# A change to a kernel

A Trainium2 kernel in raw Bass. Each change is traced through the code before it is run; then its result is given, and at the end why.

## The inputs

From the reference program:

~~~python
D_MODEL = 1024
BATCH = 1
SEQ = 1024
DEPTH = 1
DEC_BATCH = 1
DEC_SEQ = 64
PAST_LEN = 512
CHUNK = 64
D_CONV = 1024
CONV_W = 3
N_HEADS = 16
N_KV_HEADS = 4
HEAD_DIM = 64
GQA_GROUP = N_HEADS // N_KV_HEADS
WINDOW = 128
WINDOW_CHUNKS = WINDOW // CHUNK
ROPE_THETA = 10000.0
ATTN_SCALE = HEAD_DIM ** -0.5
N_EXPERTS = 64
TOP_K = 8
N_EXPERT_GROUPS = 8
TOPK_GROUPS = 4
D_EXPERT = 256
D_SHARED = 256
ROUTED_SCALE = 2.5
DISPATCH_BLOCK = 128
EPS = 1e-6
Q_DIM = N_HEADS * HEAD_DIM
KV_DIM = N_KV_HEADS * HEAD_DIM
SPLITS = (D_CONV, D_CONV, D_CONV, Q_DIM, KV_DIM, KV_DIM, D_MODEL, D_MODEL)
D_IN = sum(SPLITS)
kernel_name = 'hybrid_stream_conv_swa_moe_step'
_drawn_inputs = setup_inputs
def setup_inputs(seed: int = 0) -> dict:
    key = jax.random.key(seed)
    ks = jax.random.split(key, 24)
    def nrm(k, shape, s):
        return jax.random.normal(k, shape, jnp.float32) * s
    L = DEPTH
    return {
        'x_prompt': nrm(ks[0], (BATCH, SEQ, D_MODEL), 1.0),
        'x_sample': nrm(ks[1], (DEC_BATCH, DEC_SEQ, D_MODEL), 1.0),
        'cache_k': nrm(ks[2], (L, DEC_BATCH, WINDOW, N_KV_HEADS, HEAD_DIM), 1.0),
        'cache_v': nrm(ks[3], (L, DEC_BATCH, WINDOW, N_KV_HEADS, HEAD_DIM), 1.0),
        'state_conv': nrm(ks[4], (L, DEC_BATCH, CONV_W - 1, D_CONV), 1.0),
        'c_prompt': nrm(ks[5], (BATCH, D_MODEL), 1.0),
        'c_sample': nrm(ks[6], (DEC_BATCH, D_MODEL), 1.0),
        'w_ada': nrm(ks[7], (L, D_MODEL, 6 * D_MODEL), 0.5 * D_MODEL ** -0.5),
        'b_ada': nrm(ks[8], (L, 6 * D_MODEL), 0.02),
        'w_in': nrm(ks[9], (L, D_MODEL, D_IN), D_MODEL ** -0.5),
        'w_conv': nrm(ks[10], (L, CONV_W, D_CONV), CONV_W ** -0.5),
        'w_conv_out': nrm(ks[11], (L, D_CONV, D_MODEL), D_CONV ** -0.5),
        'w_attn_o': nrm(ks[12], (L, Q_DIM, D_MODEL), Q_DIM ** -0.5),
        'attn_sinks': nrm(ks[13], (L, N_HEADS), 0.5),
        'w_mix_out': nrm(ks[14], (L, D_MODEL, D_MODEL), D_MODEL ** -0.5),
        'w_router': nrm(ks[15], (L, D_MODEL, N_EXPERTS), D_MODEL ** -0.5),
        'router_bias': nrm(ks[16], (L, N_EXPERTS), 0.01),
        'w_exp_gate': nrm(ks[17], (L, N_EXPERTS, D_MODEL, D_EXPERT), D_MODEL ** -0.5),
        'w_exp_up': nrm(ks[18], (L, N_EXPERTS, D_MODEL, D_EXPERT), D_MODEL ** -0.5),
        'w_exp_down': nrm(ks[19], (L, N_EXPERTS, D_EXPERT, D_MODEL), D_EXPERT ** -0.5),
        'w_sh_gate': nrm(ks[20], (L, D_MODEL, D_SHARED), D_MODEL ** -0.5),
        'w_sh_up': nrm(ks[21], (L, D_MODEL, D_SHARED), D_MODEL ** -0.5),
        'w_sh_down': nrm(ks[22], (L, D_SHARED, D_MODEL), D_SHARED ** -0.5),
        'final_gain': 1.0 + nrm(ks[23], (D_MODEL,), 0.02),
    }
def setup_inputs(seed=0):
    import zlib
    import numpy as np
    out = dict(_drawn_inputs(seed))
    spreads = {}
    factors = {'attn_sinks': 8.0, 'final_gain': 2.904}
    for name, (base, spread) in spreads.items():
        noise = np.random.default_rng([zlib.crc32(name.encode()), seed]).standard_normal(out[name].shape)
        drawn = base * np.exp(spread * noise) if base else spread * noise
        out[name] = __import__('jax').numpy.asarray(drawn.astype(out[name].dtype))
    for name, factor in factors.items():
        out[name] = (out[name] * factor).astype(out[name].dtype)
    return out
~~~

## The kernel

This version passes the check below. Parts that the changes do not touch are left out, as marked.

~~~python
import numpy as np
import concourse.bass as bass
from concourse import mybir
from contextlib import ExitStack
F32 = mybir.dt.float32
F32R = mybir.dt.float32r
BF16 = mybir.dt.bfloat16
I32 = mybir.dt.int32
ALU = mybir.AluOpType
ACT = mybir.ActivationFunctionType
AX = mybir.AxisListType
P = 128
D = 1024
KT = D // P
SEQ = 1024
# ... lines 16 to 19 left out
CHUNK = 64
WINDOW = 128
NQ, NKV, HD = 16, 4, 64
HALF = HD // 2
SCALE = HD ** -0.5
# ... lines 25 to 29 left out
KVD = NKV * HD
# ... lines 31 to 53 left out
def constants():
# ... lines 55 to 71 left out
    for at, f in ((C_COS, np.cos), (C_SIN, np.sin)):
        c[:, at:at + NT * HALF] = f(ang).reshape(NT, P, HALF).transpose(1, 0, 2).reshape(P, -1)
# ... lines 74 to 85 left out
class Program:
    def __init__(self, nc, I, O):
        self.nc, self.I, self.O = nc, I, O
# ... lines 89 to 100 left out
    def kept_sem(self, name):
        return self.top.enter_context(self.nc.semaphore(name))
# ... lines 103 to 109 left out
    def sb(self, name, shape, dt=F32):
        cm = self.nc.sbuf_tensor(name, shape, dt)
        t = cm.__enter__()
        self.live[name] = cm
        return t
# ... lines 115 to 122 left out
    def load_ahead(self, sp, src, cols, sem):
        sp.dma_start(self.w_ahead[:, :, :], src[:, cols].rearrange("(k p) n -> p k n", p=P)).then_inc(sem, 16)
# ... lines 125 to 127 left out
    def build(self):
        nc = self.nc
        self.live = {}
        with self.top:
            self.con = self.sb("con", [P, C_END])
            self.ident = self.con[:, C_ID:C_ID + P]
            self.modcol = self.sb("modcol", [P, 2, 16])
            self.mod_rows = nc.dram_tensor("mod_rows", (96, P), F32, kind="Internal").ap()
# ... lines 136 to 158 left out
            self.oT = early_late[:, 0:KT * TOK].rearrange("p (k n) -> p k n", k=KT)
# ... lines 160 to 164 left out
            self.qT = self.cT[:, :, :].rearrange("p k n -> p (k n)").rearrange("p (n h q) -> p n h q", n=17, q=CHUNK)
# ... lines 166 to 172 left out
            self.kT = self.sb("kT", [P, NKV, SEQ + WINDOW + DEC])
            self.V2 = self.sb("V2", [P, 19, KVD])
# ... lines 175 to 178 left out
            self.free("V2", "kT")
# ... lines 180 to 182 left out
            self.branch("at", C_GA, "w_attn_o", self.oT, self.oT_hi, self.oT_lo)
# ... lines 184 to 195 left out
    def x_rows(self, t):
        return self.I["x_prompt"][0, t * P:(t + 1) * P, :] if t < NT - 1 else self.I["x_sample"][0]
    def front(self):
        nc, I = self.nc, self.I
        S = self.sem
# ... lines 201 to 208 left out
        proj, rot_done, roped, q_t, q_ev, v_ev, kc, kst, vst = map(
            S, ("qkv_proj", "qkv_read", "qkv_roped", "qkv_t", "qkv_ev", "qkv_v_ev", "kcache", "k_tail", "v_tail"))
        w_in = I["w_in"][0]
        w_ada = I["w_ada"][0].rearrange("(p k) n -> k p n", k=KT)
        hT, mod = self.hT, self.modcol
        kT, qT, V2 = self.kT, self.qT, self.V2
        cos = self.con[:, C_COS:C_COS + NT * HALF].rearrange("p (t h) -> p t h", h=HALF)
        sin = self.con[:, C_SIN:C_SIN + NT * HALF].rearrange("p (t h) -> p t h", h=HALF)
        with ExitStack() as st:
            sb = lambda n, s, d=F32: st.enter_context(nc.sbuf_tensor(n, s, d))
            ps = lambda n, s, d=F32: st.enter_context(nc.psum_tensor(n, s, d))
# ... lines 220 to 230 left out
            kc_ld = sb("kc_ld", [P, NKV, 2, HD])
            kkeep = sb("kkeep", [P, 2, KVD])
            vkeep = sb("vkeep", [P, 2, KVD])
            pm = ps("pm", [P, 512])
            pcol = ps("pcol", [P, 512])
            npt = ps("n1_pt", [P, 2, 512])
            pp = [ps(f"qk_pp{i}", [P, 512]) for i in range(2)]
            pt = [ps(f"qk_pt{i}", [P, 4, P]) for i in range(2)]
# ... lines 239 to 242 left out
            with nc.Block() as block:
                @block.sync
                def _(sp):
                    self.clear_old(sp)
                    def step(s):
                        rnd, k = divmod(s, KT)
                        if s >= 4:
                            sp.wait_ge(ada_step, s - 3)
                        sp.dma_start(ring[:, s % 4, :], w_ada[k][:, rnd * 2048:(rnd + 1) * 2048]).then_inc(w_ring[s % 4], 16)
                    def projection(cb):
                        sp.dma_start(w[:, cb % 2], w_in[:, C_Q + cb * 512:C_Q + (cb + 1) * 512]
                                     .rearrange("(k p) n -> p k n", p=P)).then_inc(w_loaded[cb % 2], 16)
                    for g, c in enumerate(("c_prompt", "c_sample")):
                        sp.dma_start(c_ld[:, g, :], I[c][0].rearrange("(p k) -> p k", k=KT)).then_inc(c_loaded, 16)
                    for s in range(KT):
                        step(s)
                    projection(0)
                    for s in range(KT, KT + 4):
                        step(s)
                    projection(1)
                    for s in range(KT + 4, NSTEP - 2):
                        step(s)
                    sp.wait_ge(proj, NT)
                    projection(2)
                    for s in range(NSTEP - 2, NSTEP):
                        step(s)
# ... lines 269 to 275 stand in the diff
                        sp.dma_start(O[o][0, 0, 0:keep].rearrange("w h d -> w (h d)"),
                                     I[c][0, 0, DEC:WINDOW].rearrange("w h d -> w (h d)")).then_inc(self.stored, 16)
                    sp.wait_ge(row_done, 3)
                    rows = self.mod_rows.rearrange("(g r c j) p -> c g r (j p)", g=2, r=3, c=4)
                    for c in range(4):
                        sp.dma_start(rows[c], mrow[32 * c:32 * c + 2, :, :]).then_inc(mod_stored, 16)
                    sp.wait_ge(kst, 2)
                    sp.wait_ge(vst, 2)
                    for g, (ok, ov) in enumerate((("prompt_k", "prompt_v"), ("sample_k", "sample_v"))):
                        a, b = (0, P) if g == 0 else (keep, WINDOW)
                        sp.dma_start(O[ok][0, 0, a:b].rearrange("w h d -> w (h d)"), kkeep[0:b - a, g, :]).then_inc(self.stored, 16)
# ... lines 287 to 293 stand in the diff
                    for t in range(NT):
                        R = rows_of(t)
                        if t == 2:
                            pool.wait_ge(ada_step, KT - 2)
                        if t >= 3:
                            pool.wait_ge(xn_ready, t - 2)
                        pool.dma_start(x[:R, t % 3, :], self.x_rows(t)).then_inc(x_loaded[t % 3], 16)
                    pool.wait_ge(ada_step, NSTEP)
                    for t in range(NT):
                        R = rows_of(t)
                        pool.wait_ge(ev_a, t + 1)
                        pool.wait_ge(ev_v, t + 1)
                        pool.tensor_copy(self.h_hi[:, :, t * P:t * P + R], hT[:, :, t * P:t * P + R]).then_inc(h_hi_done, 1)
                @block.tensor
                def _(pe):
                    def step(s):
                        rnd, k = divmod(s, KT)
                        pe.wait_ge(w_ring[s % 4], 16 * (s // 4 + 1))
                        if rnd and k == 0:
                            pe.wait_ge(row_done, rnd)
                        for c in range(4):
                            last = pe.matmul(pm[32 * c:32 * c + 32, :], cT[:, k, :], ring[:, s % 4, c * 512:(c + 1) * 512],
                                             start=(k == 0), stop=(k == KT - 1))
                        last.then_inc(ada_step, 1)
                    def tile(t):
# ... lines 319 to 323 left out
                        for k in range(KT):
                            last = pe.transpose(npt[:, k // 4, (k % 4) * P:(k % 4) * P + R],
                                                xn[:R, t % 2, k * P:(k + 1) * P], self.ident[:R, :R])
                        last.then_inc(xt, 1)
                    def transposes(u):
# ... lines 329 to 333 left out
                        for j in range(4):
                            last = pe.transpose(pt[u % 2][:, j, 0:R], rot[:R, u % 2, j * P:(j + 1) * P], self.ident[:R, :R])
# ... lines 336 to 341 left out
                    for j in range(4):
                        last = pe.transpose(pcol[:, j * P:(j + 1) * P], mrow[:, 0, j * P:(j + 1) * P], self.ident)
                    last.then_inc(mod_t, 1)
                    tile(0)
                    tile(1)
                    for u, (cb, t) in enumerate(units):
                        R = rows_of(t)
                        if t == 0:
                            pe.wait_ge(w_loaded[cb % 2], 16 * (cb // 2 + 1))
                        if u < NT:
                            pe.wait_ge(ev_a, u + 1)
                            pe.wait_ge(ev_v, u + 1)
                        if u >= 2:
                            pe.wait_ge(rot_done, u - 1)
                            if units[u - 2][0] == 2:
                                pe.wait_ge(v_ev, u - 2 - 2 * NT + 1)
                        for k in range(KT):
                            last = pe.matmul(pp[u % 2][:R, :], hT[:, k, t * P:t * P + R], w[:, cb % 2, k, :],
                                             start=(k == 0), stop=(k == KT - 1))
                        last.then_inc(proj, 1)
                        if u + 2 < NT:
                            tile(u + 2)
                        if u:
                            transposes(u - 1)
                        if u in LATER:
# ... lines 367 to 373 stand in the diff
                    last.then_inc(q_t, 1)
                @block.vector
                def _(dve):
                    link = self.link_of(dve, "dve")
                    def norm(t):
                        R = rows_of(t)
                        dve.wait_ge(sq, t + 1)
                        dve.tensor_scalar(m[:R, t:t + 1], ss[:R, t:t + 1], 1.0 / D, EPS, ALU.mult, ALU.add).then_inc(ms, 1)
                        dve.wait_ge(rt, t + 1)
                        link(dve.reciprocal(ri[:R, t:t + 1], r[:R, t:t + 1]))
                        if t >= 2:
                            dve.wait_ge(xt, t - 1)
                        dve.tensor_scalar(xn[:R, t % 2, :], x[:R, t % 3, :], ri[:R, t:t + 1], None,
                                          ALU.mult).then_inc(xn_ready, 1)
                    def evac(t):
                        g = int(t == NT - 1)
                        R = rows_of(t)
                        dve.wait_ge(xt, t + 1)
                        for k in range(4, 8):
                            last = dve.tensor_scalar(hT[:, k, t * P:t * P + R], npt[:, 1, (k - 4) * P:(k - 4) * P + R],
                                                     mod[:, g, 8 * SC1 + k:8 * SC1 + k + 1],
                                                     mod[:, g, 8 * SH1 + k:8 * SH1 + k + 1], ALU.mult, ALU.add)
                        last.then_inc(ev_v, 1)
                    def row(rnd):
# ... lines 398 to 400 left out
                    def rope(u):
# ... lines 402 to 407 left out
                        halves = lambda v: v[:R, 0:nh * HD].rearrange("p (h s d) -> p h s d", s=2, d=HALF)
# ... lines 409 to 411 left out
                        for half in range(2):
                            dve.tensor_tensor(tc[:, :, half, :], src[:, :, half, :], c, ALU.mult)
                            last = dve.tensor_tensor(ts[:, :, half, :], src[:, :, 1 - half, :], s, ALU.mult)
                        link(last)
                        dve.sem_inc(rot_done, 1)
                        for half, sign in enumerate((ALU.subtract, ALU.add)):
                            if cb < 2:
                                dst = halves(rot[:, u % 2, :])[:, :, half, :]
                                a, b = tc[:, :, half, :], ts[:, :, half, :]
                            else:
                                dst = rot[:R, u % 2, :].rearrange("p (h w s d) -> p h w s d", w=2, s=2, d=HALF)[:, :, :, half, :]
                                a, b = (v[:, :, half, :].unsqueeze(2).to_broadcast([R, nh, 2, HALF]) for v in (tc, ts))
# ... lines 424 to 426 left out
                        if cb == 2 and t >= NT - 2:
                            dve.tensor_copy(kkeep[:R, t - NT + 2, :].rearrange("p (h d) -> p h d", d=HD),
                                            rot[:R, u % 2, :].rearrange("p (h w d) -> p h w d", w=2, d=HD)[:, :, 0, :]).then_inc(kst, 1)
                    def split_h(t):
                        v = slice(t * P, t * P + rows_of(t))
# ... lines 432 to 447 left out
                    cols = pcol[:, :].rearrange("p (j c x) -> p c j x", c=4, x=32)
                    for g in range(2):
                        last = dve.tensor_copy(mod[:, g, :].rearrange("p (c j) -> p c j", c=4), cols[:, :, :, g])
# ... lines 451 to 467 left out
                    for h in range(2):
                        half = slice(h * CHUNK, (h + 1) * CHUNK)
                        by_set = self.sinks[half, 16:16 + NQ].rearrange("q (f g h p) -> q f p g h", f=2, g=2, h=2)[:, :, :, :, h]
                        last = dve.tensor_copy(self.sinks[half, 0:8].rearrange("q (f p g) -> q f p g", f=2, p=2), by_set)
# ... lines 472 to 474 left out
                def _(act):
                    act.wait_ge(m_zeroed, 1)
                    bias = I["b_ada"][0].rearrange("(r c n) -> c r n", r=3, c=4)
                    for c in range(4):
                        act.dma_start(mrow[32 * c:32 * c + 2, :, :], bias[c].partition_broadcast(2)).then_inc(b_loaded, 16)
                    act.dma_start(self.con[:, :], I["con"]).then_inc(self.loaded_con, 16)
# ... lines 481 to 483 left out
                    def norm(t):
                        R = rows_of(t)
                        act.wait_ge(x_loaded[t % 3], 16 * (t // 3 + 1))
                        link(act.activation(junk[:R, :], x[:R, t % 3, :], ACT.Square, accum_out=ss[:R, t:t + 1]))
                        act.sem_inc(sq, 1)
                        act.wait_ge(ms, t + 1)
                        act.activation(r[:R, t:t + 1], m[:R, t:t + 1], ACT.Sqrt).then_inc(rt, 1)
                    def evac(t):
                        g = int(t == NT - 1)
                        R = rows_of(t)
                        act.wait_ge(xt, t + 1)
                        for k in range(4):
                            last = act.activation(hT[:, k, t * P:t * P + R], npt[:, 0, k * P:k * P + R],
                                                  ACT.Identity, bias=mod[:, g, 8 * SH1 + k:8 * SH1 + k + 1],
                                                  scale=mod[:, g, 8 * SC1 + k:8 * SC1 + k + 1])
                        last.then_inc(ev_a, 1)
                    def values(u):
                        cb, t = units[u]
                        R = rows_of(t)
                        act.wait_ge(rot_done, u + 1)
                        v = pp[u % 2][:R, KVD:2 * KVD]
                        if t >= NT - 2:
                            act.copy(vkeep[:R, t - NT + 2, :], v).then_inc(vst, 1)
                        if t < NT - 1:
# ... lines 508 to 515 stand in the diff
                        cb, t = units[u]
                        R = rows_of(t)
                        act.wait_ge(q_t, u + 1)
                        if cb < 2:
                            for c in range(R // CHUNK):
                                last = act.copy(qT[:, 2 * t + c, cb * 4:cb * 4 + 4, :], pt[u % 2][:, :, c * CHUNK:(c + 1) * CHUNK])
                        else:
                            at = t * P if t < NT - 1 else SEQ + WINDOW
                            last = act.copy(kT[:, :, at:at + R], pt[u % 2][:, :, 0:R])
                        last.then_inc(q_ev, 1)
                    norm(0)
                    norm(1)
                    act.wait_ge(mod_col, 1)
                    for t in range(2):
                        evac(t)
                        norm(t + 2)
                    for u, (cb, t) in enumerate(units):
                        if cb == 2:
                            values(u)
                        if u + 2 < NT:
                            evac(u + 2)
                        if u + 4 < NT:
                            norm(u + 4)
                        if u:
                            heads(u - 1)
                    heads(NU - 1)
                    act.wait_ge(q_t, NU + 1)
                    act.copy(kT[:, :, SEQ:SEQ + WINDOW], pt[NU % 2][:, :, :]).then_inc(q_ev, 1)
    def attention(self):
        nc, I = self.nc, self.I
        S = self.sem
        zero_set, zeroed = S("zero_set"), S("sums_zeroed")
        sc_done, mx, sexp, pn, t1d, ev, od, oev = map(
            S, ("at_scores", "at_max", "at_exp", "at_probs", "at_t", "at_ev",
                "at_o", "at_oev"))
        self.branch_w = {"at": self.kept_sem("mg_at_w"), "cv": self.kept_sem("mg_cv_w")}
        kT, qT, V2, oT = self.kT, self.qT, self.V2, self.oT
        units = [(n, hf) for n in range(17) for hf in range(2)]
        def keys(n):
            if n == 16:
                return SEQ, WINDOW, DEC, 16, 18
            if n == 0:
                return 0, CHUNK, 0, 0, None
            if n == 1:
                return 0, P, 0, 0, None
            return (n - 2) * CHUNK, P, CHUNK, n - 2, n
        with ExitStack() as st:
            sb = lambda n, s, d=F32: st.enter_context(nc.sbuf_tensor(n, s, d))
            ps = lambda n, s, d=F32: st.enter_context(nc.psum_tensor(n, s, d))
            sink, nsink = self.sinks[:, 0:8], self.sinks[:, 8:16]
            zero = sb("zero", [P, 256])
            m = sb("at_m", [P, 2, 4])
            nm = sb("at_nm", [P, 2, 4])
            ds_ = sb("at_ds", [P, 2, 4])
            es = sb("at_es", [P, 2, 4])
            rs = sb("at_rs", [P, 2, 4])
            z = sb("at_z", [P, 2, 4])
# ... lines 573 to 583 stand in the diff
                    self.clear_old(sp)
                    self.load_ahead(sp, I["w_in"][0], slice(C_GA, C_GA + P), self.branch_w["at"])
                    sp.wait_ge(zero_set, 1)
                    for t in range(NT):
                        R = rows_of(t)
                        sp.dma_start(self.sum_rows[t * P:t * P + R, :].rearrange("r (a n) -> r a n", n=256),
                                     zero[:R, :].unsqueeze(1).to_broadcast([R, D // 256, 256])).then_inc(zeroed, 16)
                    sp.wait_ge(zeroed, 16 * NT)
                @block.gpsimd
                def _(pool):
                    pool.memset(zero[:, :], 0.0).then_inc(zero_set, 1)
                @block.tensor
                def _(pe):
                    def scores(u):
                        n, hf = units[u]
                        ks, a, b, _, _ = keys(n)
                        if u >= 2:
                            pe.wait_ge(sexp, u - 1)
                        for i in (0, 2, 1, 3):
                            half, g = slice(i // 2 * HD, i // 2 * HD + HD), hf * 2 + i % 2
                            last = pe.matmul(sc[u % 2][:, i // 2, (i % 2) * 192:(i % 2) * 192 + a + b],
                                             qT[half, n, 2 * g:2 * g + 2, :], kT[half, g, ks:ks + a + b],
                                             start=True, stop=True)
                        last.then_inc(sc_done, 1)
                    def transposes(u):
                        n, hf = units[u]
                        _, a, b, _, _ = keys(n)
                        pe.wait_ge(pn, u + 1)
# ... lines 612 to 635 stand in the diff
                    for u in range(len(units)):
                        if u + 2 < len(units):
                            scores(u + 2)
                        transposes(u)
                        if u:
                            values(u - 1)
                    values(len(units) - 1)
                @block.vector
                def _(dve):
                    link = self.link_of(dve, "dve")
                    def head(u):
                        n, hf = units[u]
                        _, a, b, _, _ = keys(n)
                        b2 = u % 2
                        dve.wait_ge(sc_done, u + 1)
                        v = sc[b2][:, :, 0:384].rearrange("p b (a k) -> p b a k", a=2)[:, :, :, 0:a + b]
                        link(dve.tensor_reduce(m[:, b2, :].rearrange("p (b a) -> p b a", b=2), v, AX.X, ALU.max))
                        link(dve.scalar_tensor_tensor(nm[:, b2, :], m[:, b2, :], -SCALE, nsink[:, hf * 4:hf * 4 + 4], ALU.mult, ALU.min))
                        dve.tensor_tensor(ds_[:, b2, :], sink[:, hf * 4:hf * 4 + 4], nm[:, b2, :], ALU.add).then_inc(mx, 1)
                    def tail(u):
                        n, hf = units[u]
                        _, a, b, _, _ = keys(n)
                        b2 = u % 2
                        dve.wait_ge(sexp, u + 1)
                        link(dve.tensor_tensor(z[:, b2, :], rs[:, b2, :], es[:, b2, :], ALU.add))
                        link(dve.reciprocal(rz[:, b2, :], z[:, b2, :]))
                        dve.tensor_tensor(pr[:, b2, :, 0:a + b], pr[:, b2, :, 0:a + b],
# ... lines 663 to 665 left out
                    for u in range(len(units)):
                        tail(u)
                        if u + 2 < len(units):
                            head(u + 2)
                @block.scalar
                def _(act):
                    link = self.link_of(act, "act")
                    def exps(u):
                        n, hf = units[u]
                        _, a, b, _, _ = keys(n)
                        b2 = u % 2
                        act.wait_ge(mx, u + 1)
                        if u >= 2:
                            act.wait_ge(t1d, u - 1)
                        act.activation(es[:, b2, :], ds_[:, b2, :], ACT.Exp)
                        for i in range(4):
                            last = act.activation(pr[:, b2, i, 0:a + b], sc[b2][:, i // 2, (i % 2) * 192:(i % 2) * 192 + a + b],
                                                  ACT.Exp, bias=nm[:, b2, i:i + 1], scale=SCALE, accum_out=rs[:, b2, i:i + 1])
                        last.then_inc(sexp, 1)
                    def evac(u):
                        n, hf = units[u]
                        _, a, b, _, _ = keys(n)
                        act.wait_ge(t1d, u + 1)
                        if u >= 2:
# ... lines 690 to 710 stand in the diff
        S = self.sem
        LEN = SEQ + DEC + 4
        w_in = I["w_in"][0]
        w_loaded = [self.conv_w, S("cv_w1"), S("cv_w2")]
        small = self.conv_small
        job, c_read, x_read, b_read, st_t, st_ev, tail_ready, tail_t, tail_ev = map(
            S, ("cv_job", "cv_c_read", "cv_x_read", "cv_b_read", "cv_state_t", "cv_state_ev",
                "cv_tail_ready", "cv_tail_t", "cv_tail_ev"))
        w_hi, w_lo = S("cv_w_hi"), S("cv_w_lo")
        cT = self.cT
        h = (self.h_hi, self.h_lo)
        PASSES = ((0, 0), (0, 1), (1, 0))
        with ExitStack() as st:
            sb = lambda n, s, d=F32: st.enter_context(nc.sbuf_tensor(n, s, d))
            ps = lambda n, s, d=F32: st.enter_context(nc.psum_tensor(n, s, d))
            piece = lambda i: self.cv_room[:, i * D:(i + 1) * D].rearrange("p (k n) -> p k n", k=KT)
            w = [self.w_ahead, piece(0), piece(1)]
            wp = [[self.cv_split[:, 2 * i + j, :].rearrange("p (k n) -> p k n", k=KT) for j in range(2)] for i in range(3)]
            rows, trow = self.cv_small[0:40, 0, :], self.cv_small[0:32, 1, :]
            wst = sb("cv_wst", [P, 40])
            cb = [sb(f"cv_c{i}", [P, TOK]) for i in range(2)]
            u = [sb(f"cv_u{i}", [P, LEN]) for i in range(2)]
            acc = sb("cv_acc", [P, LEN - 2])
            tail = sb("cv_tail", [P, 32])
            ph = [ps(f"cv_ph{i}", [P, 4, 512]) for i in range(2)]
            COLS = (C_C, C_X, C_B)
            def pieces(half):
                p = ph[half]
# ... lines 739 to 742 left out
            with nc.Block() as block:
                @block.sync
                def _(sp):
                    self.clear_old(sp)
                    def load(i, jj):
                        at = COLS[jj % 3] + jj // 3 * P
                        cols = slice(at, at + P) if isinstance(i, int) and i == 0 else bass.ds(i * 256 + at, P)
                        sp.dma_start(w[jj % 3][:, :, :], w_in[:, cols].rearrange("(k p) n -> p k n", p=P)).then_inc(w_loaded[jj % 3], 16)
# ... lines 751 to 760 left out
                    self.load_ahead(sp, w_in, slice(C_GC, C_GC + P), self.branch_w["cv"])
# ... lines 762 to 766 left out
                def _(pe):
                    pe.wait_ge(small, 32)
                    pe.transpose(ph[0][:, 0, 0:40], rows[:, :], self.ident[0:40, 0:40]).then_inc(st_t, 1)
# ... lines 770 to 787 left out
                    pe.transpose(ph[0][0:32, 0, 0:P], tail[:, :], self.ident).then_inc(tail_t, 1)
                @block.scalar
                def _(act):
                    def split(i, jj):
                        act.wait_ge(w_loaded[jj % 3], i * 32 + (jj // 3 * 16 + 16))
                        act.copy(wp[jj % 3][0][:, :, :], w[jj % 3][:, :, :]).then_inc(w_hi, 1)
                    def step(i, last):
                        for jj in range(6):
                            s = jj // 3
                            act.wait_ge(job, i * 6 + (jj + 1))
                            if jj % 3 == 0:
                                act.wait_ge(x_read, i * 2 + (s + 1))
                                act.copy(cb[s][:, :].rearrange("p (c n) -> p c n", n=CH), ph[(3 * s) % 2][:, :, 0:CH]).then_inc(c_read, 1)
# ... lines 801 to 809 left out
                    act.copy(trow[:, :], ph[0][0:32, 0, 0:P]).then_inc(tail_ev, 1)
                @block.vector
                def _(dve):
# ... lines 813 to 829 left out
                    def step(i, last_step):
# ... lines 831 to 835 left out
                        for s in range(2):
# ... lines 837 to 843 left out
                            for at, pv, a, b in pieces((3 * s + 1) % 2):
                                last = dve.tensor_tensor(cut(u[s][:, at + 2:at + 2 + b - a], b - a), cut(cb[s][:, a:b], b - a), pv, ALU.mult)
# ... lines 846 to 853 left out
                            for g, at in enumerate((SEQ, SEQ + DEC + 2)):
                                link(dve.tensor_copy(tail[:, g * 16:g * 16 + 16].rearrange("p (j k) -> p j k", k=KT)[:, :, bass.ds(m, 1)].rearrange("p j k -> p (j k)"),
                                                u[s][:, at:at + 2]))
                            dve.wait_ge(job, i * 6 + (3 * s + 3))
                            for at, pv, a, b in pieces((3 * s + 2) % 2):
                                dst = cT[:, :, a:b][:, bass.ds(m, 1), :].rearrange("p k n -> p (k n)")
                                last = dve.tensor_tensor(cut(dst, b - a), cut(acc[:, at:at + b - a], b - a), pv, ALU.mult)
# ... lines 861 to 871 left out
    def branch(self, name, gate_at, out_name, x32, x_hi, x_lo):
        nc, I = self.nc, self.I
        S = self.sem
        first = name == "at"
# ... lines 876 to 886 left out
        flat = self.mod_rows.rearrange("r p -> (r p)")
# ... lines 888 to 890 left out
        with ExitStack() as st:
            sb = lambda n, s, d=F32: st.enter_context(nc.sbuf_tensor(n, s, d))
            ps = lambda n, s, d=F32: st.enter_context(nc.psum_tensor(n, s, d))
            wp = [[sb(f"mg_{name}_{o}_{n}", [P, KT, P], F32R) for n in ("hi", "lo")] for o in ("gate", "out")]
            t = sb(f"mg_{name}_t", [P, NCH, CH])
            ph = [ps(f"mg_{name}_ph{i}", [P, 4, 512]) for i in range(2)]
            with nc.Block() as block:
                @block.sync
                def _(sp):
                    self.clear_old(sp)
                    def load(o, i):
                        src, at = ((I["w_in"][0], gate_at), (I[out_name][0], 0))[o]
                        cols = bass.ds(i * P + at, P) if not isinstance(i, int) else slice(i * P + at, i * P + at + P)
                        sp.dma_start(w[:, :, :], src[:, cols].rearrange("(k p) n -> p k n", p=P)).then_inc(loaded, 16)
                    if first:
                        for a, b, src in ((0, 24, I["w_conv"][0]), (24, 40, I["state_conv"][0, 0])):
# ... lines 907 to 914 left out
                    if first:
                        sp.wait_ge(w_lo, KT * 2)
                        self.load_ahead(sp, I["w_in"][0], slice(C_C, C_C + P), self.conv_w)
                    else:
                        sp.wait_ge(job, KT * 2 - 1)
                        sp.dma_start(self.mix_w[:, :, 0:D], I["w_mix_out"][0].rearrange("(k p) n -> p k n", p=P)).then_inc(self.mix_w_loaded, 16)
                        for g in range(2):
                            for n, v in enumerate((G1, SH2, SC2)):
                                at = (g * 48 + v * 8) * P
                                sp.dma_start(self.mix_bc[:, g, n, :], flat[at:at + D].partition_broadcast(P)).then_inc(self.mix_bc_loaded, 16)
# ... lines 925 to 943 left out
                def _(act):
                    def split(o, i):
                        act.wait_ge(loaded, i * 32 + (o * 16 + 16))
                        act.copy(wp[o][0][:, :, :], w[:, :, :]).then_inc(w_hi, 1)
# ... lines 948 to 957 left out
                    for k in range(KT):
                        act.copy(x[0][:, k, :], x32[:, k, :]).then_inc(x_hi_done, 1)
# ... lines 960 to 992 left out
    def mix_and_route(self):
        nc, I = self.nc, self.I
        S = self.sem
# ... lines 996 to 1015 left out
        with ExitStack() as st:
            sb = lambda n, s, d=F32: st.enter_context(nc.sbuf_tensor(n, s, d))
            ps = lambda n, s, d=F32: st.enter_context(nc.psum_tensor(n, s, d))
# ... lines 1019 to 1078 left out
            pm = [ps(f"mx_pm{i}", [P, 2, 512]) for i in range(2)]
            pt = ps("mx_pt", [P, 2, 512])
            pl = [ps(f"mx_pl{i}", [P, 512]) for i in range(2)]
# ... lines 1082 to 1092 left out
            with nc.Block() as block:
                @block.sync
                def _(sp):
                    self.clear_old(sp)
                    sp.dma_start(wr[:, :, :], I["w_router"][0].rearrange("(k p) n -> p k n", p=P)).then_inc(wr_loaded, 16)
                    sp.dma_start(bias[:, :], I["router_bias"][0].partition_broadcast(P)).then_inc(bias_l, 16)
# ... lines 1099 to 1108 left out
                    for t in range(NT):
# ... lines 1110 to 1115 left out
                        if t == 2:
                            for dst, n in ((wg, "w_sh_gate"), (wu, "w_sh_up"), (wdn, "w_sh_down")):
                                sp.dma_start(dst[:, :, :], I[n][0].rearrange("(k p) n -> p k n", p=P)).then_inc(sh_loaded, 16)
# ... lines 1119 to 1131 left out
                    for w in range(2):
                        e = sp.value_load(self.ord_e[0:1, w:w + 1], min_val=0, max_val=NE - 1)
                        src = [I[n][0][bass.ds(e, 1)].rearrange("e (p k) n -> p (e k n)", p=P) for n in ("w_exp_gate", "w_exp_up", "w_exp_down")]
# ... lines 1135 to 1141 left out
                def _(pe):
# ... lines 1143 to 1151 left out
                    def trans(t):
# ... lines 1153 to 1156 left out
                        for k in range(KT):
                            last = pe.transpose(pt[:, k // 4, (k % 4) * P:(k % 4) * P + R],
                                                h2[:R, t % 2, k * P:(k + 1) * P], self.ident[:R, :R])
# ... lines 1160 to 1170 left out
                    def unit(q):
# ... lines 1172 to 1177 left out
                        for half, v in enumerate((wg, wu)):
                            for k in range(KT):
                                last = pe.matmul(ph(q)[:, half, 0:CH], v[:, k, f * P:(f + 1) * P], h2T[:, k, c * CH:(c + 1) * CH],
# ... lines 1181 to 1223 left out
                def _(act):
                    link = self.link_of(act, "act")
                    def evac(t):
                        R = rows_of(t)
                        act.wait_ge(t_done, t + 1)
                        for h in range(2):
                            last = act.copy(h2T[:, 4 * h:4 * h + 4, t * P:t * P + R],
# ... lines 1231 to 1262 left out
                def _(dve):
# ... lines 1264 to 1284 left out
                    def choose(t):
# ... lines 1286 to 1307 left out
                        if t == NT - 1:
                            link(dve.memset(mask[CHUNK:P, t, :], 0.0))
# ... lines 1310 to 1316 left out
                    dve.memset(score[CHUNK:P, NT - 1, :], 0.5)
# ... lines 1318 to 1400 left out
    def experts(self):
        nc, I, O = self.nc, self.I, self.O
        S = self.sem
# ... lines 1404 to 1409 left out
        flat = self.mod_rows.rearrange("r p -> (r p)")
# ... lines 1411 to 1421 left out
        srcs = (I["w_exp_gate"][0], I["w_exp_up"][0], I["w_exp_down"][0])
# ... lines 1423 to 1425 left out
        with ExitStack() as st:
            sb = lambda n, s, d=F32: st.enter_context(nc.sbuf_tensor(n, s, d))
            ps = lambda n, s, d=F32: st.enter_context(nc.psum_tensor(n, s, d))
# ... lines 1429 to 1444 left out
            pt = [ps(f"ex_pt{i}", [P, 4, P]) for i in range(2)]
            pgu = ps("ex_pgu", [P, 2 * DE])
            py = [ps(f"ex_py{j}", [P, 512]) for j in range(2)]
            ph_bank = ps("ex_ph", [P, 512])
            ph = ph_bank[:, 0:NF * P].rearrange("p (f n) -> p f n", f=NF)
            ptail = [ps(f"cb_p{j}", [P, 512]) for j in range(2)]
# ... lines 1451 to 1465 left out
            def table(eng, t, at, top):
                return eng.value_load(t[0:1, bass.ds(at, 1)], min_val=0, max_val=top)
            def gu_piece(part, slot, q):
                k = slice(2 * q, 2 * q + 2)
# ... lines 1470 to 1479 left out
            with nc.Block() as block:
                @block.sync
                def _(sp):
# ... lines 1483 to 1511 left out
                    for g in range(2):
                        at = (g * 48 + G2 * 8) * P
                        put(g2b[:, g, :], flat[at:at + D].partition_broadcast(P))
                    put(gain, I["final_gain"].partition_broadcast(P))
# ... lines 1516 to 1594 left out
                def _(pe):
                    m = pairs_of(pe)
                    def rows(o, landed, lo_value):
                        pe.wait_ge(rows_gathered[o], landed)
                        for r in range(2):
                            if lo_value is not None:
                                pe.wait_ge(x_lo, lo_value + r)
                            for k in range(4):
                                last = pe.transpose(pt[r][:, k, :], xr_k[o][:, 4 * r + k, :], self.ident)
# ... lines 1604 to 1615 left out
                    def hiddens(b):
                        pe.wait_ge(hidden, b + 1)
                        for f in range(NF):
                            last = pe.transpose(ph[:, f, :], h_f[:, f, :], self.ident)
# ... lines 1620 to 1632 left out
                    def last_sums(t):
# ... lines 1634 to 1640 left out
                        for j in range(2):
                            cols = slice(j * 512, (j + 1) * 512)
                            for f in range(NF):
                                pe.matmul(psum[t % 4][j][:R, :], a_[:, f, t * P:t * P + R], wd[:, f, cols], start=(f == 0), stop=False)
                            last = pe.matmul(psum[t % 4][j][:R, :], self.ident[:R, :R], x2[t][:R, cols], start=False, stop=True)
# ... lines 1646 to 1648 left out
                    rows(0, 16, None)
                    gates(0, 0, 0)
                    rows(1, 16, 3)
# ... lines 1652 to 1654 left out
                    def step(b, next_rows=None):
                        ordinal = table(pe, self.blk_ord, b + 1, NE - 1)
                        gates(b + 1, ordinal, ordinal % 2)
                        if next_rows is not None:
                            rows(*next_rows)
# ... lines 1660 to 1671 left out
                def _(act):
                    m = pairs_of(act)
                    def split_gu(ordinal, slot):
                        act.wait_ge(w_loaded[0], ordinal * 16 + 16)
                        act.wait_ge(w_loaded[1], ordinal * 16 + 16)
                        for q in range(NQ4):
                            act.copy(gu_piece(0, slot, q), gu_raw(slot, q)).then_inc(gu_hi, 1)
                    def split_dn(ordinal, slot):
                        act.wait_ge(w_loaded[2], ordinal * 16 + 16)
                        for j in range(2):
                            act.copy(dn_piece(0, slot, j), dn_raw(slot, j)).then_inc(dn_hi, 1)
                    def columns(b):
                        for r in range(2):
                            act.wait_ge(transposed, b * 2 + (r + 1))
                            act.copy(xT[0][:, 4 * r:4 * r + 4, :], pt[r][:, :, :]).then_inc(x_hi, 1)
                    def y_out(o, b, landed):
                        act.wait_ge(y_stored[o], landed)
                        for j in range(2):
                            act.wait_ge(down, b * 2 + (j + 5))
                            act.copy(y[o][:, j, :], py[j][:, :]).then_inc(y_ready, 1)
# ... lines 1692 to 1694 left out
                    def hiddens(b):
                        act.wait_ge(h_transposed, b + 1)
                        act.copy(hT[0][:, :, :], ph[:, :, :]).then_inc(h_hi, 1)
# ... lines 1698 to 1791 left out
                    def out(t):
                        R = rows_of(t)
                        dve.wait_ge(rt, t + 1)
                        link(dve.reciprocal(ri[:R, t:t + 1], r[:R, t:t + 1]))
                        if t >= 3:
                            dve.wait_ge(o_stored[t % 3], 16 * (t // 3))
                        dve.scalar_tensor_tensor(out_rows[:R, t % 3, :], sums[t][:R, :], ri[:R, t:t + 1], gain[:R, :],
                                                 ALU.mult, ALU.mult).then_inc(o_ready, 1)
# ... lines 1800 to 1817 left out
_OUTS = [("y_prompt", (1, SEQ, D)), ("y_sample", (1, DEC, D)), ("prompt_conv", (1, 1, 2, D)),
         ("prompt_k", (1, 1, WINDOW, NKV, HD)), ("prompt_v", (1, 1, WINDOW, NKV, HD)),
         ("sample_conv", (1, 1, 2, D)), ("sample_k", (1, 1, WINDOW, NKV, HD)), ("sample_v", (1, 1, WINDOW, NKV, HD))]
# ... lines 1821 to 1836 left out
~~~

## The check

Each version is built for the chip and then run in the instruction-level simulator with its race detector on. The run must end, and the outputs must be finite and agree with the reference within bounds. A version can fail by a data race, a semaphore race, a deadlock, NaN or inf, wrong values, a read of memory that it has not written, or a refusal by the build. The simulator fills memory that was never written with NaN and refuses most reads of bytes that still belong to an earlier tile.

## Change 1, to the kernel above

~~~diff
--- before.py
+++ after.py
@@ -269,7 +269,10 @@
                     sp.dma_start(self.sinks[:, 16:16 + NQ], I["attn_sinks"][0].partition_broadcast(P)).then_inc(sink_loaded, 16)
                     for twin in range(2):
                         sp.dma_start(kc_ld[:, :, twin, :], I["cache_k"][0, 0]).then_inc(kc, 16)
-                    sp.dma_start(V2[:, 16, :], I["cache_v"][0, 0].rearrange("w h d -> w (h d)")).then_inc(kc, 16)
+                    cache_v = I["cache_v"][0, 0].rearrange("w h d -> w (h d)")
+                    sp.dma_start(V2[:, 16, :], cache_v).then_inc(kc, 16)
+                    sp.dma_start(V2[0:CHUNK, 17, :], cache_v[CHUNK:WINDOW]).then_inc(kc, 16)
+                    sp.dma_start(V2[CHUNK:P, 18, :], cache_v[0:CHUNK]).then_inc(kc, 16)
                     O = self.O
                     keep = WINDOW - DEC
                     for o, c in (("sample_k", "cache_k"), ("sample_v", "cache_v")):
@@ -287,7 +290,7 @@
                         sp.dma_start(O[ov][0, 0, a:b].rearrange("w h d -> w (h d)"), vkeep[0:b - a, g, :]).then_inc(self.stored, 16)
                     self.n_stored += 6
                     sp.wait_ge(self.stored, 16 * self.n_stored)
-                    sp.wait_ge(kc, 48)
+                    sp.wait_ge(kc, 80)
                     sp.wait_ge(mod_stored, 64)
                 @block.gpsimd
                 def _(pool):
@@ -367,7 +370,7 @@
                             for s in range(KT + 2 * (u - LATER[0]), KT + 2 * (u - LATER[0]) + 2):
                                 step(s)
                     transposes(NU - 1)
-                    pe.wait_ge(kc, 48)
+                    pe.wait_ge(kc, 80)
                     pe.wait_ge(q_ev, NU - 1)
                     for h in range(NKV):
                         last = pe.transpose(pt[NU % 2][:, h, :], kc_ld[:, h, :, :].rearrange("w t d -> w (t d)"), self.ident)
@@ -508,8 +511,11 @@
                             act.copy(V2[:, 2 * t, :], v)
                             if t:
                                 act.copy(V2[CHUNK:P, 2 * t - 1, :], v[0:CHUNK])
+                            else:
+                                act.copy(V2[CHUNK:P, 15, :], v[0:CHUNK])
                             last = act.copy(V2[0:CHUNK, 2 * t + 1, :], v[CHUNK:P])
                         else:
+                            act.copy(V2[CHUNK:P, 17, :], v)
                             last = act.copy(V2[0:CHUNK, 18, :], v)
                         last.then_inc(v_ev, 1)
                     def heads(u):
@@ -573,11 +579,11 @@
             rz = sb("at_rz", [P, 2, 4])
             pr = sb("at_p", [P, 2, 4, 192])
             pt1 = sb("at_pt1", [P, 2, 512])
-            pt2 = sb("at_pt2", [CHUNK, 2, 512])
+            pt2 = sb("at_pt2", [P, 2, 256])
             sc = [ps(f"at_s{i}", [P, 2, 512]) for i in range(2)]
             p1 = ps("at_p1", [P, 512])
-            p2 = ps("at_p2", [CHUNK, 512])
-            po = [ps(f"at_po{i}", [P, 512]) for i in range(2)]
+            p2 = ps("at_p2", [P, 512])
+            po = ps("at_po", [P, 2, 512])
             with nc.Block() as block:
                 @block.sync
                 def _(sp):
@@ -612,24 +618,35 @@
                         if u:
                             pe.wait_ge(ev, u)
                         for i in range(4):
-                            last = pe.transpose(p1[0:a, i * P:(i + 1) * P], pr[:, u % 2, i, 0:a], self.ident)
+                            at = b if i % 2 else 0
+                            last = pe.transpose(p1[0:a, i * P:(i + 1) * P], pr[:, u % 2, i, at:at + a], self.ident)
                         if b:
-                            for i in range(4):
-                                last = pe.transpose(p2[:, i * P:(i + 1) * P], pr[:, u % 2, i, a:a + b], self.ident)
+                            flat = pr[:, u % 2, :, :].rearrange("p i n -> p (i n)")
+                            for half in range(2):
+                                at = half * 2 * 192 + a
+                                last = pe.transpose(p2[:, half * P:(half + 1) * P], flat[:, at:at + 2 * b], self.ident)
                         last.then_inc(t1d, 1)
                     def values(u):
                         n, hf = units[u]
                         _, a, b, va, vb = keys(n)
                         pe.wait_ge(ev, u + 1)
-                        if u >= 2:
-                            pe.wait_ge(oev, u - 1)
+                        if u:
+                            pe.wait_ge(oev, u)
+                        cols = slice(0, P)
+                        long_at = (va, (17 if n == 16 else n - 1) if b else va)
+                        short_at = (vb, 18 if n == 16 else 15 if n == 2 else n - 3)
                         for g in range(2):
                             kv = (hf * 2 + g) * HD
-                            for at, keys_n, w in ((va, a, pt1), (vb, b, pt2)):
-                                for half in range(2 if keys_n else 0):
-                                    i = half * 2 + g
-                                    last = pe.matmul(po[u % 2][half * HD:half * HD + HD, g * P:g * P + P], V2[0:keys_n, at, kv:kv + HD],
-                                                     w[0:keys_n, u % 2, i * P:(i + 1) * P], start=(w is pt1), stop=(w is pt2 or b == 0))
+                            for half in range(2):
+                                i = half * 2 + g
+                                last = pe.matmul(po[half * HD:half * HD + HD, g, cols], V2[0:a, long_at[g], kv:kv + HD],
+                                                 pt1[0:a, u % 2, i * P:(i + 1) * P], start=True, stop=(b == 0))
+                        for half in range(2 if b else 0):
+                            for g in range(2):
+                                kv = (hf * 2 + g) * HD
+                                rows = slice(g * CHUNK, g * CHUNK + CHUNK)
+                                last = pe.matmul(po[half * HD:half * HD + HD, g, cols], V2[rows, short_at[g], kv:kv + HD],
+                                                 pt2[rows, u % 2, half * P:(half + 1) * P], start=False, stop=True)
                         last.then_inc(od, 1)
                     scores(0)
                     scores(1)
@@ -690,21 +707,21 @@
                             act.wait_ge(od, u - 1)
                         last = act.copy(pt1[0:a, u % 2, :], p1[0:a, :])
                         if b:
-                            last = act.copy(pt2[:, u % 2, :], p2[:, :])
+                            last = act.copy(pt2[:, u % 2, :], p2[:, 0:256])
                         last.then_inc(ev, 1)
                     def out(u):
                         n, hf = units[u]
                         act.wait_ge(od, u + 1)
-                        act.copy(oT[:, hf * 4:hf * 4 + 4, n * CHUNK:(n + 1) * CHUNK],
-                                 po[u % 2][:, 0:4 * CHUNK].rearrange("p (j q) -> p j q", q=CHUNK)).then_inc(oev, 1)
+                        act.copy(oT[:, hf * 4:hf * 4 + 4, n * CHUNK:(n + 1) * CHUNK].rearrange("p (g j) q -> p g j q", g=2),
+                                 po[:, :, 0:P].rearrange("p g (j q) -> p g j q", q=CHUNK)).then_inc(oev, 1)
                     exps(0)
                     exps(1)
                     for u in range(len(units)):
                         evac(u)
+                        if u:
+                            out(u - 1)
                         if u + 2 < len(units):
                             exps(u + 2)
-                        if u:
-                            out(u - 1)
                     out(len(units) - 1)
     def conv_branch(self):
         nc, I, O = self.nc, self.I, self.O
~~~

### Trace

1. Diff, in order.
 - front/sync: two more DMAs, `cache_v[CHUNK:WINDOW]` into `V2[0:64, 17]` and `cache_v[0:CHUNK]` into `V2[64:128, 18]`, both on `kc`.
 - Both `kc` waits move from 48 to 80 (end of sync, PE before the cache transposes).
 - front/ACT `values`: new copies into `V2[64:128, 15]` at t = 0 and `V2[64:128, 17]` at t = 8.
 - attention buffers: `pt2` becomes [128, 2, 256], `p2` becomes [128, 512], and two `po` tiles become one [128, 2, 512].
 - PE `transposes`: odd i takes columns from `b`; `p2` gets two 128-wide transposes.
 - PE `values`: waits `oev` at u; new V2 indices, new matmul order, `po` bank by g.
 - ACT: `pt2` copy of 256 columns, `out` with a 4-D pattern, `out(u-1)` ahead of `exps(u+2)`.

2. `kc` count: two twins give 32 and three V2 DMAs give 48, in total 80. Both waits ask for 80, the full sum, so no partial mix of increments can meet them. The sync wait at the end of the block also covers the new V2 bytes before attention starts. Shapes are [64, 256] on both sides of each new DMA.

3. Does any writer overlap in V2? `values` writes `V2[:, 2t]`, `V2[64:, 2t-1]` for t = 1..7 (slots 1 to 13) and `V2[0:64, 2t+1]` (slots 1 to 15). The upper half of slot 15 is therefore written only by the new copy at t = 0, with chunk 0. Slot 17: the DMA has rows 0:64, ACT rows 64:128. Slot 18: ACT has rows 0:64, the DMA rows 64:128. All disjoint. The new copies stand before the `last` copy that raises `v_ev`, so `pp` is not released until the queue, strict FIFO on ScalarE, has passed them; the block end follows before PE reads V2. At t = 8, v has 64 rows, matching `V2[64:128, 17]`.

4. Are key and value rows paired? Slot j holds chunk j in rows 0:64 and chunk j+1 in rows 64:128.
 - n = 0: a = 64, b = 0, slot 0 rows 0:64 for both g. n = 1: a = 128, slot 0.
 - n = 2: keys are chunks 0, 1, 2. g = 0: probabilities 0:128 with slot 0, short chunk 2 in slot 2 rows 0:64. g = 1: probabilities 64:192 with slot 1 (chunks 1, 2), short chunk 0 in slot 15 rows 64:128, which step 3 wrote.
 - n = 9: g = 0 uses slots 7 and 9; g = 1 uses slot 8 (chunks 8, 9) and slot 6 rows 64:128 (chunk 7). That is chunks 7, 8, 9.
 - n = 15: g = 0 slots 13 and 15 lower (chunk 15); g = 1 slot 14 and slot 12 upper (chunk 13).
 - n = 16: g = 0 slot 16 and slot 18 lower, the new values. g = 1 slot 17 (cache 64:128, then the new values) and slot 18 upper (cache 0:64).
 Each matches the key order of `kT` starting at ks.

5. Does the wide transpose pick the right columns? Row i of `pr` is 192 wide and b is nonzero only with a = 128, b = 64, so every column is written. half = 0: flat 128:256 is i = 0 columns 128:192, then i = 1 columns 0:64. half = 1: at = 384 + 128 = 512, giving i = 2 columns 128:192 and i = 3 columns 0:64. After the transpose rows 0:64 belong to g = 0 and rows 64:128 to g = 1, just as `rows` reads them in `pt2[rows, u % 2, half * P:...]`. `p2` columns 0:256 are all written, and only those are copied. The weights `V2[rows, ...]` and the moving `pt2[rows, ...]` start at the same partition.

6. PSUM budget: sc 4 banks, p1 1, p2 1, po 2, making 8, as before. `pt2` drops from 4 KiB to 2 KiB per partition.

7. Can one `start=True` destroy another partial sum? The four long matmuls own (bank g, partition half): four different bank × quadrant-pair regions. The Trainium skill's PSUM page says that `first_mm` clears only the bank and the quadrants written, so each short matmul finds its own bits set and adds. For b = 0 the long matmul stops its group itself. Having both halves of a bank open together is also what the old inner loop did.

8. Short matmuls for g = 1 use array rows 64:128, g = 0 uses rows 0:64. The PSUM page warns that different row tiles writing one bank × quadrant collide. Here g = 0 always writes bank 0 and g = 1 bank 1, so those two row tiles are never in one bank. The long ones use all 128 rows, or for n = 0 rows 0:64 in both banks. The only row tile at 64 in `values` writes bank 1, and what directly precedes it there spans all rows, which shares its array rows; the n = 0 matmuls from rows 0:64 wrote bank 1 earlier, and PE's `oev` wait covers them, because `out(u-1)` had waited for `od`.

9. `po` is now single. values(u) waits `oev` ≥ u, meaning that out(u-1) has read it. u = 0 has no wait; u = 1 waits 1; u = 33 waits 33. out(u) waits `od` ≥ u+1, raised by the last matmul, and matmuls complete in program order. Neither a race nor a bank conflict follows on `po`.

10. Could the tighter wait deadlock?
 - PE iteration 1: scores(3) needs exps(1), issued before the ACT loop. transposes(1) needs evac(0) and tail(1). values(0) needs evac(0).
 - ACT iteration 1: evac(1) needs transposes(1), then out(0) needs values(0), then exps(3).
 - PE iteration 2: scores(4) needs exps(2), ACT iteration 0. transposes(2) needs evac(1) and tail(2). values(1) needs out(0), which stands in ACT iteration 1 behind evac(1) only.
 - General u: out(u-1) needs values(u-1), which PE issues after transposes(u). transposes(u) needs tail(u), hence exps(u) from ACT iteration u-2, and evac(u-1). scores(u+2) ahead of it needs the same exps(u). None of these stands behind out(u-1).
 - The end: values(32) in PE iteration 33, then out(32), then values(33) with `oev` at 33, then out(33). No cycle.

11. Buffer reuse: evac(u) waits `od` ≥ u-1 before overwriting `pt1` and `pt2`, so values(u-2) has finished. transposes(u) waits `ev` ≥ u before overwriting p1 and p2. exps(u) waits `t1d` ≥ u-1 before `pr`, and `t1d` rises on the last transpose, now the second wide one. All still cover the new operands.

12. `out`: columns 0:128 of bank g, split into j and q, go to oT row hf*4 + g*2 + j. The old flat column g*128 + j*64 + q led to the same row. Both patterns are 128 × 2 × 2 × 64, and ScalarE may read PSUM.

13. Forecast: no fault appears. The riskiest new access is g = 1's short read of `V2[64:128, 15]` at n = 2, closed by `act.copy(V2[CHUNK:P, 15, :], v[0:CHUNK])`. The single `po` is closed by `pe.wait_ge(oev, u)` with `out(u - 1)` following `evac(u)`. The version should pass.

Verdict before the run: it passes the check (chance of passing: 91 in 100).

### Result

The version passed the check. It also gave the right result on a Trainium2 chip.

## Why change 1 passed

A near version failed with a data race:

~~~text
PsumBankConflict: PSUM bank conflict (core 0): PE WRITE(at_po) and the earlier Activation READ(at_po) both use PSUM bank 6, partitions 0-31, and nothing orders them: the earlier instruction is Activation instruction #155 and engine PE is only synchronized with Activation instructions through #149.
Prior Instruction I-2795 : ACT TensorCopy wait:S[at_o]>=1 out=[dt.float32@early_late_set:[[9216, 128], [1088, 4], [1, 64]]] in=[dt.float32@at_po_set:[[1024, 128], [512, 2], [1, 128]]]  update:S[at_oev]++1
[cut]
~~~

From that version to this one:

~~~diff
--- before.py
+++ after.py
@@ -631,7 +631,7 @@
                         _, a, b, va, vb = keys(n)
                         pe.wait_ge(ev, u + 1)
-                        if u >= 2:
-                            pe.wait_ge(oev, u - 1)
-                        cols = slice(u % 2 * P, u % 2 * P + P)
+                        if u:
+                            pe.wait_ge(oev, u)
+                        cols = slice(0, P)
                         long_at = (va, (17 if n == 16 else n - 1) if b else va)
                         short_at = (vb, 18 if n == 16 else 15 if n == 2 else n - 3)
@@ -714,13 +714,13 @@
                         act.wait_ge(od, u + 1)
                         act.copy(oT[:, hf * 4:hf * 4 + 4, n * CHUNK:(n + 1) * CHUNK].rearrange("p (g j) q -> p g j q", g=2),
-                                 po[:, :, u % 2 * P:u % 2 * P + P].rearrange("p g (j q) -> p g j q", q=CHUNK)).then_inc(oev, 1)
+                                 po[:, :, 0:P].rearrange("p g (j q) -> p g j q", q=CHUNK)).then_inc(oev, 1)
                     exps(0)
                     exps(1)
                     for u in range(len(units)):
                         evac(u)
+                        if u:
+                            out(u - 1)
                         if u + 2 < len(units):
                             exps(u + 2)
-                        if u:
-                            out(u - 1)
                     out(len(units) - 1)
     def conv_branch(self):
~~~

The easiest place to break was the merged `po`. It is one [128, 2, 512] tile, so consecutive units share its two banks; the old kernel alternated two one-bank tiles with `po[u % 2]`, and there `pe.wait_ge(oev, u - 1)` was enough.

The near version kept that weaker wait and alternated only columns with `cols = slice(u % 2 * P, u % 2 * P + P)`. For u = 1 it had no `oev` wait, so `values(1)` could write while `out(0)` still read. The message shows this reader: it waits `S[at_o]>=1`, which is `out(0)`, reading bank 6, with PE ordered only through #149 while the read is #155. The PE unit is not named, but the counts fit `values(1)`: the five activations of `exps(3)` stand between the last copy of `evac(1)` and `out(0)`, so #149 is that copy, the one that `pe.wait_ge(ev, u + 1)` waits for at u = 1. Disjoint columns do not help, because the Trainium skill's PSUM page says engines must be kept apart per bank × quadrant, and the message applies the same rule.

In the passing version `pe.wait_ge(oev, u)` holds `values(u)` until `out(u-1)` is done. Moving `out(u - 1)` ahead of `exps(u + 2)` shortens that wait. By the printed waits the old order would have no cycle either; that order with the new wait was not run. Other risks close too: V2 slots 15, 17 and 18 have every read half written, and the short matmuls of g = 0 and g = 1 write different banks.

The trace in hindsight. The forecast was right. Step 9 decided it: values(u) waits for `oev` at u, so the single `po` is free. Step 10 added that this stronger wait forms no cycle. Recounted: `kc` reaches 80 from five DMAs, PSUM holds 4 + 1 + 1 + 2 = 8 banks, `pt2` takes 2 KiB per partition, and at n = 2, 9, 15 and 16 the slots match the key order. Steps 10 and 11 rest partly on `tail`, whose end with the `pn` increment is left out; the pass settles this for the simulator, and the chip's right result supports it there. Step 13 ranked the V2 slot 15 read first, while the near version broke at `po`, which step 13 also named.

To carry over. When two alternating PSUM tiles are merged into one, recheck the PE's reuse wait against the immediately preceding unit's ScalarE read, because separate columns of one bank do not separate the engines.
